# A change to a kernel

A Trainium2 kernel in Tile. Each change is traced through the code before it is run; then its result is given, and at the end why.

## The inputs

From the reference program:

~~~python
D_MODEL = 1024
BATCH = 1
SEQ = 512
DEPTH = 1
ML_HEADS = 4
ML_HEAD_DIM = 128
ML_WIDTH = ML_HEADS * ML_HEAD_DIM
ML_CHUNK = 128
CONV_WIDTH = 4
ATT_Q_HEADS = 8
ATT_KV_HEADS = 2
ATT_HEAD_DIM = 64
ATT_WIDTH = ATT_Q_HEADS * ATT_HEAD_DIM
ATT_KV_WIDTH = ATT_KV_HEADS * ATT_HEAD_DIM
WINDOW = 128
ROPE_THETA = 10000.0
D_MIX = ML_WIDTH + ATT_WIDTH
COL_SIZES = (2 * ML_WIDTH, ML_WIDTH, ML_WIDTH, ML_HEADS, ML_HEADS, ATT_WIDTH, ATT_KV_WIDTH, ATT_KV_WIDTH)
SPLIT_POINTS = tuple(sum(COL_SIZES[:i + 1]) for i in range(len(COL_SIZES) - 1))
D_IN_PROJ = sum(COL_SIZES)
N_GROUPS = 4
EXPERTS_PER_GROUP = 8
N_EXPERTS = N_GROUPS * EXPERTS_PER_GROUP
TOP_K_INNER = 2
D_EXPERT = 256
LN_EPS = 1e-5
ALPHA = (2.0 * DEPTH) ** 0.25
BETA = (8.0 * DEPTH) ** -0.25
kernel_name = "hymba_mlstm_swa_hiermoe_deepnorm"
~~~

The reference program's inputs, by name, type and shape:

~~~text
x: float32 [1, 512, 1024]
w_in: float32 [1, 1024, 2824]
conv_w: float32 [1, 4, 1024]
conv_b: float32 [1, 1024]
mlstm_gate_bias: float32 [1, 2, 4]
mlstm_norm_w: float32 [1, 512]
attn_sinks: float32 [1, 8]
w_out: float32 [1, 1024, 1024]
ln1_w: float32 [1, 1024]
ln1_b: float32 [1, 1024]
w_group_router: float32 [1, 1024, 4]
b_group_router: float32 [1, 4]
w_expert_router: float32 [1, 1024, 32]
b_expert_router: float32 [1, 32]
w_exp_gate: float32 [1, 32, 1024, 256]
w_exp_up: float32 [1, 32, 1024, 256]
w_exp_down: float32 [1, 32, 256, 1024]
ln2_w: float32 [1, 1024]
ln2_b: float32 [1, 1024]
~~~

## The kernel

This version passes the check below. Parts that the changes do not touch are left out, as marked.

~~~python
from itertools import chain
import numpy as np
import concourse.bass as bass
import concourse.tile as tile
from concourse import mybir
from concourse._compat import with_exitstack
from concourse.masks import make_identity
F32 = mybir.dt.float32
F32R = mybir.dt.float32r
BF16 = mybir.dt.bfloat16
F16 = mybir.dt.float16
I32 = mybir.dt.int32
U32 = mybir.dt.uint32
AF = mybir.ActivationFunctionType
OP = mybir.AluOpType
AX = mybir.AxisListType
ENG = mybir.EngineType
T = 512
DM = 1024
NCH = 4
P = 128
DIN = 2824
NE = 32
DE = 256
CAP = 64
NBLK = 48
ALPHA = 2.0 ** 0.25
EPS = 1e-5
BIG = 200000.0
SLOT = 1056
N0, NM, NR, NX = 12, 18, 10, 0
XPAIRS = 1
NV = 2
def ap_of(src, offset, dims):
    return bass.AP(tensor=src.tensor, offset=src.offset + offset, ap=dims)
@with_exitstack
def layer_kernel(ctx, tc, x, w_in, conv_w, conv_b, gate_bias, norm_w, sinks, w_out, ln1_w, ln1_b,
                 w_gr, b_gr, w_er, b_er, w_gate, w_up, w_down, ln2_w, ln2_b, cos_t, sin_t, out,
                 dbg=None):
    nc = tc.nc
    V, A, G, TE, SP = nc.vector, nc.scalar, nc.gpsimd, nc.tensor, nc.sync
    C = ctx.enter_context(tc.tile_pool(name="consts", bufs=1))
    W = ctx.enter_context(tc.tile_pool(name="small", bufs=2))
    PS = ctx.enter_context(tc.tile_pool(name="psum", bufs=1, space=bass.MemoryType.PSUM))
    DR = ctx.enter_context(tc.tile_pool(name="dram", bufs=1, space=bass.MemoryType.DRAM))
    ctx.enter_context(tc.manual_schedule(engines={ENG.SP}))
    pools = {}
    def open_pool(key, n, size, side):
        cm = tc.tile_pool(name=key, bufs=n, side=side, reuse_waits="tile")
        pools[key] = (cm, cm.__enter__(), size)
    def close_pool(key):
        pools.pop(key)[0].__exit__(None, None, None)
    def slot(name, dt=F32, pool="mix"):
        _, p_, n = pools[pool]
        return p_.tile([P, n], dt, tag="s", name=name)
    free = []
    def open_ring(key, n, side):
        open_pool(key, n, DM, side)
        free.extend([key] * n)
    def rslot(name):
        key = free.pop(0)
        return slot(name, pool=key)[:, :DM], key
    open_ring("ring0", N0, "left")
    open_pool("mix", NM, SLOT, "left")
    open_pool("wr", NR, SLOT, "left")
    open_pool("xt", 8, DM, "right")
    def bank(name, n=512, tag="m"):
        return PS.tile([P, n], F32, tag=tag, name=name, bufs={"m": 4, "t": 2, "pj": 2}[tag])
    def show(name, ap):
        if dbg is not None and name in dbg:
            SP.dma_start(dbg[name], ap)
    x2 = x.rearrange("b s d -> (b s) d")
    o2 = out.rearrange("b s d -> (b s) d")
    win = w_in[0]
    yd = DR.tile([2 * T, DM], F32, name="yd")
    COLS = [(2048, 264), (2312, 256), (2568, 256)] + [(256 * i, 256) for i in range(8)]
    raws = {}
    def load_w(i):
        c0, n = COLS[i]
        r = []
        for h in range(2):
            t = slot("wraw", pool="wr")[:, :4 * n].rearrange("p (j n) -> p j n", j=4)
            SP.dma_start(t, ap_of(win, h * 512 * DIN + c0, [[DIN, P], [P * DIN, 4], [1, n]]))
            r.append(t)
        raws[i] = r
    xc = []
    for c in range(NCH):
        t = slot("xc")[:, :DM]
        SP.dma_start(t, x2[c * P:(c + 1) * P])
        xc.append(t)
        if c == 0:
            load_w(0)
    ident = C.tile([P, P], F32, name="ident")
    make_identity(nc, ident)
    def bload(t, src, n):
        G.dma_start(t, ap_of(src, 0, [[0, P], [1, n]]))
        return t
    gbias = bload(C.tile([P, 8], F32, name="gbias"), gate_bias, 8)
    def par(*steps):
        steps = list(steps)
        while steps:
            for g in list(steps):
                if next(g, True):
                    steps.remove(g)
    def split(hi, lo, src, eng=V):
        A.activation(hi, src, AF.Copy)
        eng.tensor_tensor(lo, src, hi, op=OP.subtract)
    def mm3(o, lh, ll, rh, rl, start, stop):
        TE.matmul(o, lh, rh, start=start, stop=False)
        TE.matmul(o, ll, rh, start=False, stop=False)
        TE.matmul(o, lh, rl, start=False, stop=stop)
    def rsqrt(o, v, n):
        G.tensor_scalar(o, v, EPS, None, op0=OP.add)
        G.tensor_tensor(o, o, mhalf[:, 0:n], op=OP.pow)
    def ln_apply(xin, st, w, b, xo):
        mv = W.tile([P, 2], F32, name="lnmv")
        V.bn_aggr(mv, st)
        rs = W.tile([P, 1], F32, name="lnrs")
        rsqrt(rs, mv[:, 1:2], 1)
        for h in range(2):
            hs = slice(h * 512, (h + 1) * 512)
            V.scalar_tensor_tensor(xin[:, hs], xin[:, hs], mv[:, 0:1], w[:, hs], op0=OP.subtract,
                                   op1=OP.mult)
            V.scalar_tensor_tensor(xo[:, hs], xin[:, hs], rs, b[:, hs], op0=OP.mult, op1=OP.add)
    xh = [slot("xh", F32R, "xt").rearrange("p (j n) -> p j n", j=2) for _ in range(4)]
    xl = [slot("xl", F32R, "xt").rearrange("p (j n) -> p j n", j=2) for _ in range(4)]
    def x_t(c):
        for g in range(2):
            p_ = bank("xt", tag="t").rearrange("p (j n) -> p j n", j=4)
            for j in range(4):
                k = g * 4 + j
                TE.transpose(p_[:, j], xc[c][:, k * P:(k + 1) * P], ident)
            for h in range(2):
                q = g * 2 + h
                split(xh[q][:, :, c * P:(c + 1) * P], xl[q][:, :, c * P:(c + 1) * P],
                      p_[:, 2 * h:2 * h + 2])
    ws = {}
    def split_w(i):
        raw = raws.pop(i)
        n = COLS[i][1]
        r = []
        for h in range(2):
            hi = slot("wh", F32R, "wr")[:, :4 * n].rearrange("p (j n) -> p j n", j=4)
            lo = slot("wl", F32R, "wr")[:, :4 * n].rearrange("p (j n) -> p j n", j=4)
            split(hi, lo, raw[h])
            r.append((hi, lo))
        ws[i] = r
    def xs_mm(o, i, c):
        for j in range(8):
            hi, lo = ws[i][j // 4]
            cs = slice(c * P, (c + 1) * P)
            mm3(o, xh[j // 2][:, j % 2, cs], xl[j // 2][:, j % 2, cs], hi[:, j % 4], lo[:, j % 4],
                j == 0, j == 7)
    tq = {}
# ... lines 155 to 157 left out
    gates = C.tile([P, NCH, 8], F32, name="gates")
    def unit_att(i, c):
# ... lines 160 to 167 left out
        elif i == 1:
            A.copy(tq[c][:, off:off + n], p_[:, :n])
        else:
            A.copy(tq[c][:, off:648], p_[:, :648 - off])
            A.copy(av[:, c], p_[:, 648 - off:n])
    qk = [slot("qk")[:, :DM].rearrange("p (j n) -> p j n", j=2) for _ in range(4)]
    def qk_of(m):
        return qk[m // 2][:, m % 2]
    def unit_qk(m):
        i, half = 3 + m // 2, m % 2
# ... lines 178 to 191 left out
        V.scalar_tensor_tensor(qk_of(m), th, 1.0, acc, op0=OP.add, op1=OP.mult)
# ... lines 193 to 196 left out
    def unit_v(i, h):
        hf = i - 7
        p_ = bank("pj", tag="pj").rearrange("p (c n) -> p c n", c=2)
        for a in range(2):
            xs_mm(p_[:, a], i, 2 * h + a)
        A.copy(va[h][:, :, 2 * hf:2 * hf + 2, 0:128], p_.rearrange("p c (h d) -> p c h d", h=2))
    def unit_o(i, h):
        hf = i - 9
        hs = slice(hf * 256, (hf + 1) * 256)
        p_ = bank("pj", tag="pj").rearrange("p (c n) -> p c n", c=2)
        for a in range(2):
            xs_mm(p_[:, a], i, 2 * h + a)
        A.activation(og[h][:, :, hs], p_, AF.Tanh, scale=0.5)
        V.scalar_tensor_tensor(og[h][:, :, hs], og[h][:, :, hs], 1.0,
                               nw[:, None, hs].to_broadcast([P, 2, 256]), op0=OP.add, op1=OP.mult)
# ... lines 212 to 222 left out
        cs = cosd[:, c].rearrange("p (t d) -> p t d", t=2)
# ... lines 224 to 236 left out
    def att_t(c):
        s = rq[c]
        p_ = bank("qt", tag="t").rearrange("p (j n) -> p j n", j=4)
        for j in range(4):
            TE.transpose(p_[:, j], s[:, j * P:(j + 1) * P], ident)
        A.copy(attT[c // 2][:, c % 2], p_)
        p2 = bank("kt", tag="t").rearrange("p (j n) -> p j n", j=4)
        for v in range(2):
            TE.transpose(p2[:, v], s[:, 512 + v * P:512 + (v + 1) * P], ident)
        A.copy(kT[:, :, c * P:(c + 1) * P], p2[:, 0:2])
    def att_s(c, v):
        if v == 0:
            pr[c] = slot("pr")[:, :DM].rearrange("p (h n) -> p h n", h=8)
            den[c] = W.tile([P, 5, 8], F32, name="den")
# ... lines 251 to 282 left out
    def att_p(c, v):
        p_ = bank("pt", tag="t").rearrange("p (h n) -> p h n", h=4)
        for h in range(4):
            TE.transpose(p_[:, h], pr[c][:, 4 * v + h], ident)
        t = slot("pT")[:, :DM].rearrange("p (t h n) -> p t h n", t=2, h=4)
        pT[c, v] = t
        V.tensor_mul(t[:, 1], p_, triu[:, None].to_broadcast([P, 4, P]))
        if c:
            V.tensor_mul(t[:, 0], p_, kprev[:, None].to_broadcast([P, 4, P]))
    def att_o(c):
        p_ = bank("av")
        for t in ((0, 1) if c else (1,)):
            for v in range(2):
                TE.matmul(p_[64 * v:64 * v + 64], av[:, c - 1 + t, 64 * v:64 * v + 64],
                          pT[c, v][:, t].rearrange("p h n -> p (h n)"),
                          start=(t == 0 or c == 0), stop=(t == 1))
        A.copy(attT[c // 2][:, c % 2], p_.rearrange("p (g n) -> p g n", g=4))
# ... lines 300 to 305 left out
    mcol = C.tile([P, 4], F32, name="mcol")
    tok = C.tile([P, 4, NCH, 4], F32, name="tok")
    dec = C.tile([P, NCH, 4], F32, name="dec")
    V.memset(mcol, 0.0)
    def gates_lf():
        f = gates[:, :, 4:8]
        u = W.tile([P, NCH, 4], F32, name="glf")
        V.scalar_tensor_tensor(u, f, -1.0, f, op0=OP.mult, op1=OP.min)
        A.activation(u, u, AF.Exp)
        A.activation(u, u, AF.Ln, bias=1.0)
        V.scalar_tensor_tensor(lfp[:, :, 0:4], f, 0.0, u, op0=OP.min, op1=OP.subtract)
        V.tensor_copy(ip[:, :, 0:4], gates[:, :, 0:4])
    def gates_rows():
        l2 = lfp.rearrange("p c h -> p (c h)")
        p_ = bank("gr", tag="t")
        TE.matmul(p_[:, 0:P], l2, triu, start=True, stop=True)
        TE.matmul(p_[:, P:2 * P], ip.rearrange("p c h -> p (c h)"), ident, start=True, stop=False)
        TE.matmul(p_[:, P:2 * P], l2, ntriu, start=False, stop=True)
        ab, ta = row[0], row[1]
        V.tensor_copy(ab, p_[:, 0:P])
        V.tensor_copy(ta, p_[:, P:2 * P])
        cm = row[2]
        V.tensor_tensor_scan(cm, ta, ta, -3e38, op0=OP.max, op1=OP.max)
        for c in range(NCH - 1):
            r = slice(32 * c, 32 * c + 4)
            V.scalar_tensor_tensor(mcol[32 * c + 32:32 * c + 36, 0:1], cm[r, P - 1:P], mcol[r, 0:1],
                                   ab[r, P - 1:P], op0=OP.max, op1=OP.add)
        V.tensor_scalar(cm, cm, mcol[:, 0:1], None, op0=OP.max)
        V.tensor_scalar(mcol[:, 1:2], cm[:, P - 1:P], -1.0, None, op0=OP.mult)
        V.tensor_tensor(ab, ab, cm, op=OP.add)
        A.activation(row[3], cm, AF.Exp, bias=mcol[:, 0:1], scale=-1.0)
        A.activation(row[4], ab, AF.Exp, scale=-1.0)
        A.activation(row[5], ta, AF.Exp, bias=mcol[:, 1:2])
        A.activation(mcol[:, 2:3], mcol[:, 0:1], AF.Exp, bias=mcol[:, 1:2])
        V.tensor_scalar(cm, cm, -1.0, None, op0=OP.mult)
    def gates_tok():
        p_ = bank("gt", tag="t").rearrange("p (q n) -> p q n", q=4)
        for q, r in enumerate((1, 3, 4, 5)):
            TE.transpose(p_[:, q], row[r], ident)
        V.tensor_copy(tok, p_.rearrange("p q (c h) -> p q c h", c=NCH)[:, :, :, 0:4])
        V.tensor_scalar(tok[:, 3], tok[:, 3], 0.25 * 128.0 ** -0.5, None, op0=OP.mult)
        p2 = bank("gd", tag="t")
        TE.matmul(p2[:, 0:P], mcol[:, 2:3].to_broadcast([P, P]), ident, start=True, stop=True)
        V.tensor_copy(dec, p2[:, 0:P].rearrange("p (c h) -> p c h", c=NCH)[:, :, 0:4])
    st = {}
    hml = {}
    def ml_w(c):
        p_ = bank("mw").rearrange("p (h n) -> p h n", h=4)
        TE.matmul(p_, identb, negm[:, None].to_broadcast([P, 4, P]), start=True, stop=False)
        for h in range(4):
            r = 32 * c + h
            TE.matmul(p_[:, h], ident[:, r:r + 1].to_broadcast([P, P]), row[2], start=False, stop=h == 3)
        st[c] = slot("st")[:, :DM].rearrange("p (t h n) -> p t h n", t=2, h=4)
        for h in range(4):
            A.activation(st[c][:, 0, h], p_[:, h], AF.Exp, bias=tok[:, 0, c, h:h + 1])
    def ml_s(c):
        p_ = bank("ms").rearrange("p (h n) -> p h n", h=4)
        cs = slice(c * P, (c + 1) * P)
        for h in range(4):
            TE.matmul(p_[:, h], qk_of(4 + h)[:, cs], qk_of(h)[:, cs], start=True, stop=True)
        V.scalar_tensor_tensor(st[c][:, 0], p_, 0.25 * 128.0 ** -0.5, st[c][:, 0], op0=OP.mult,
                               op1=OP.mult)
        if c < NCH - 1:
            p2 = bank("mk", tag="t").rearrange("p (h n) -> p h n", h=4)
            for h in range(4):
                TE.transpose(p2[:, h], qk_of(4 + h)[:, cs], ident)
            for h in range(4):
                A.activation(st[c][:, 1, h], p2[:, h], AF.Copy, scale=tok[:, 3, c, h:h + 1])
    def ml_n(c):
        cs = slice(c * P, (c + 1) * P)
        vc = va[c // 2][:, c % 2]
        if c % 2 == 0:
# ... lines 378 to 380 left out
        sm = W.tile([P, 4, 4], F32, name="mls")
        for g in range(2):
            pi = bank("ni")[:, 0:258].rearrange("p (h d) -> p h d", h=2)
            for a in range(2):
                h = 2 * g + a
                TE.matmul(pi[:, a], st[c][:, 0, h], vc[:, h], start=True, stop=True)
            if c:
                pc = bank("nc")[:, 0:258].rearrange("p (h d) -> p h d", h=2)
                for a in range(2):
                    h = 2 * g + a
                    TE.matmul(pc[:, a], qk_of(h)[:, cs], cst[:, h], start=True, stop=True)
                for a in range(2):
                    h = 2 * g + a
                    A.activation(num[:, h], pc[:, a], AF.Copy, scale=tok[:, 1, c, h:h + 1])
                V.tensor_add(num[:, 2 * g:2 * g + 2], num[:, 2 * g:2 * g + 2], pi)
            else:
                A.copy(num[:, 2 * g:2 * g + 2], pi)
        V.scalar_tensor_tensor(sm[:, 0], num[:, :, 128], -1.0, num[:, :, 128], op0=OP.mult, op1=OP.max)
        V.tensor_max(sm[:, 0], sm[:, 0], tok[:, 2, c])
        V.reciprocal(sm[:, 0], sm[:, 0])
        V.tensor_mul(hc, num[:, :, 0:128], sm[:, 0, :, None].to_broadcast([P, 4, P]))
        bs = W.tile([P, 4, 6], F32, name="mlb")
        mv = W.tile([P, 4, 2], F32, name="mlmv")
        for h in range(4):
            V.bn_stats(bs[:, h], hc[:, h])
            V.bn_aggr(mv[:, h], bs[:, h])
        rsqrt(sm[:, 1], mv[:, :, 1], 4)
        for h in range(4):
            V.tensor_scalar(hc[:, h], hc[:, h], mv[:, h, 0:1], sm[:, 1, h:h + 1], op0=OP.subtract,
                            op1=OP.mult)
    def ml_g(c):
        hc = hml[c // 2][:, c % 2].rearrange("p h d -> p (h d)")
        V.tensor_mul(hc, hc, og[c // 2][:, c % 2])
    def ml_c(c):
        vc = va[c // 2][:, c % 2]
        for g in range(2):
            pu = bank("nu")[:, 0:258].rearrange("p (h d) -> p h d", h=2)
            for a in range(2):
                h = 2 * g + a
                TE.matmul(pu[:, a], st[c][:, 1, h], vc[:, h], start=True, stop=True)
            for a in range(2):
                h = 2 * g + a
                if c:
                    V.scalar_tensor_tensor(cst[:, h], cst[:, h], dec[:, c, h:h + 1], pu[:, a],
                                           op0=OP.mult, op1=OP.add)
                else:
                    V.tensor_copy(cst[:, h], pu[:, a])
    def load_part(e, i):
        src = (w_gate, w_up, w_down)[i // 2][0]
        a = src[e] if isinstance(e, int) else src[bass.ds(e, 1)].rearrange("o k n -> (o k) n")
        t, key = rslot("we")
        keys.append(key)
        if i >= 4:
            SP.dma_start(t, a.rearrange("(p j) n -> p j n", p=P)[:, i - 4])
        else:
            t = t.rearrange("p (j n) -> p j n", j=4)
            SP.dma_start(t, a.rearrange("(p j) n -> p j n", p=P)[:, 4 * (i % 2):4 * (i % 2) + 4])
        return t
    keys = []
    def release(p, down):
        free.extend(keys[12 * p + 8:12 * p + 12] if down else keys[12 * p:12 * p + 8])
    loads = [(p, i, b) for p in range(16) for i in range(6) for b in range(2)]
    pairs = {p: ([], []) for p in range(16)}
    def prefetch(n):
        while loads and n > 0:
            p, i, b = loads.pop(0)
            pairs[p][b].append(load_part(2 * p + b, i))
            n -= 1
    def load_pair(es):
        r = ([], [])
        for i in range(6):
            for b in range(2):
                r[b].append(load_part(es[b], i))
        return r
    def need(i):
        if i not in raws:
            load_w(i)
        split_w(i)
    with tc.manual_schedule(engines={ENG.PE, ENG.DVE, ENG.Activation}):
        x_t(0)
        need(0)
        x_t(1)
        for c in range(NCH):
            unit_att(0, c)
            if c < 2:
                x_t(c + 2)
    identb = C.tile([P, P], BF16, name="identb")
    G.tensor_copy(identb, ident)
    onesb = C.tile([P, P], BF16, name="onesb")
    G.memset(onesb, 1.0)
    def tri(name, mult, op, dt=F32, val=1.0, fill=0.0):
        t = C.tile([P, P], F32, name=name) if dt == F32 else W.tile([P, P], F32, name="trif", bufs=1)
        G.memset(t, val)
        G.affine_select(t, t, pattern=[[mult, P]], compare_op=op, fill=fill, base=0,
                        channel_multiplier=-mult)
        if dt == F32:
            return t
        u = C.tile([P, P], dt, name=name)
        G.tensor_copy(u, t)
        return u
    sink = bload(C.tile([P, 8], F32, name="sink"), sinks, 8)
    csn = slot("csn")
# ... lines 483 to 486 left out
    cw = C.tile([P, 4, 8], F32, name="cw")
    for j in range(4):
        G.dma_start(cw[:, j], ap_of(conv_w, j * DM, [[1, P], [P, 8]]))
    cb = C.tile([P, 8], F32, name="cb")
    G.dma_start(cb, ap_of(conv_b, 0, [[1, P], [P, 8]]))
    triu = tri("triu", 1, OP.is_ge)
    ktri = tri("ktri", -1, OP.is_ge, I32)
    negm = tri("negm", 1, OP.is_ge, BF16, val=0.0, fill=-1e30)
    stril = tri("stril", 1, OP.is_gt, BF16)
    ntriu = C.tile([P, P], F32, name="ntriu")
    G.tensor_scalar(ntriu, triu, -1.0, None, op0=OP.mult)
    kprev = C.tile([P, P], F32, name="kprev")
    G.tensor_scalar(kprev, triu, -1.0, 1.0, op0=OP.mult, op1=OP.add)
    nw = bload(csn[:, 512:1024], norm_w, 512)
    G.tensor_scalar(nw, nw, 0.5, None, op0=OP.mult)
    rw = C.tile([P, 8, 36], F32, name="rw")
    G.dma_start(rw[:, :, 0:4], ap_of(w_gr, 0, [[4, P], [4 * P, 8], [1, 4]]))
    G.dma_start(rw[:, :, 4:36], ap_of(w_er, 0, [[32, P], [32 * P, 8], [1, 32]]))
    rb = C.tile([P, 36], F32, name="rb")
    G.dma_start(rb[:, 0:4], ap_of(b_gr, 0, [[0, P], [1, 4]]))
    G.dma_start(rb[:, 4:36], ap_of(b_er, 0, [[0, P], [1, 32]]))
    mhalf = C.tile([P, 4], F32, name="mhalf")
    G.memset(mhalf, -0.5)
    iot = C.tile([P, 2 * P], F32, name="iot")
    G.iota(iot, pattern=[[1, 2 * P]], base=0, channel_multiplier=0, allow_small_or_imprecise_dtypes=True)
    iot64 = C.tile([P, 7], F32, name="iot64")
    G.iota(iot64, pattern=[[64, 7]], base=64, channel_multiplier=0, allow_small_or_imprecise_dtypes=True)
    destc = C.tile([P, NCH, 2], F32, name="destc")
    G.iota(destc, pattern=[[P, NCH], [T, 2]], base=1, channel_multiplier=1,
           allow_small_or_imprecise_dtypes=True)
    for i in (1, 2):
        need(i)
# ... lines 519 to 542 left out
    units += [(i, unit_o, (i, h)) for i in (9, 10) for h in range(2)]
    for u, (i, f, a) in enumerate(units):
        if i not in ws:
            need(i)
# ... lines 547 to 553 left out
    def load_wo(kt):
        t = slot("wo", pool="wr")[:, :DM]
        if kt < 4:
            SP.dma_start(t, wo[kt * P:(kt + 1) * P])
        else:
            for v in range(2):
                SP.dma_start(t[64 * v:64 * v + 64], ap_of(wo, (512 + v * 256 + (kt - 4) * 64) * DM,
                                                          [[DM, 64], [1, DM]]))
        pool = "wr" if kt >= 4 else "wo"
        hi = slot("woh", F32R, pool)[:, :DM]
        lo = slot("wol", F32R, pool)[:, :DM]
        split(hi, lo, t, V if kt >= 4 else G)
        wos[kt] = (hi, lo)
    x1, x1h, x1l, amh, mlm, pys = [], [], [], {}, {}, {}
    def pair_of(d, c, name):
        if c // 2 not in d:
            d[c // 2] = [slot(name, F32R)[:, :DM].rearrange("p (c k n) -> p c k n", c=2, k=4)
                         for _ in range(2)]
        return [t[:, c % 2] for t in d[c // 2]]
    def att_split(c):
        hi, lo = pair_of(amh, c, "ams")
        split(hi, lo, attT[c // 2][:, c % 2])
    def ml_split(c):
        p_ = bank("mt", tag="t").rearrange("p (h n) -> p h n", h=4)
        for h in range(4):
            TE.transpose(p_[:, h], hml[c // 2][:, c % 2, h], ident)
        hi, lo = pair_of(mlm, c, "mls")
        split(hi, lo, p_)
    def out_mm(c, att, halves=(0, 1)):
        hi, lo = pair_of(amh if att else mlm, c, "")
        if att:
            pys[c] = [bank("py", tag="pj" if c == 2 else "m") for _ in range(2)]
        for h in halves:
            hs = slice(h * 512, (h + 1) * 512)
            for k in range(4):
                wh, wl = wos[4 * att + k]
                mm3(pys[c][h], hi[:, k], lo[:, k], wh[:, hs], wl[:, hs], bool(att) and k == 0,
                    not att and k == 3)
    def vec(name, src, t=None):
        t = slot(name)[:, :DM] if t is None else t
        SP.dma_start(t, ap_of(src, 0, [[0, P], [1, DM]]))
        return t
    ohs = C.tile([P, NCH, NE], BF16, name="ohs")
    rsc = slot("rsc")
    oh = rsc[:, 768:1024].rearrange("p (c k e) -> p c k e", c=NCH, k=2)
    rank = C.tile([P, NCH, 2], F32, name="rank")
    idf = C.tile([P, NCH, 2], F32, name="idf")
    cola = C.tile([P, NCH, 2], F32, name="cola")
    cwt = C.tile([P, NCH, 2], F32, name="cwt")
    gl8s = [C.tile([P, 8], F32, name=f"gl8{i}") for i in range(NCH)]
# ... lines 604 to 606 left out
    def norm_a(c, halves=(0, 1)):
        xc_ = x1[c]
        if c not in n1:
            n1[c] = (W.tile([P, 2, 6], F32, name="lnst"), W.tile([P, 4], F32, name="lnmv"))
        s6, mv = n1[c]
        for h in halves:
            hs = slice(h * 512, (h + 1) * 512)
            V.scalar_tensor_tensor(xc_[:, hs], xc_[:, hs], ALPHA, pys[c][h], op0=OP.mult, op1=OP.add)
            V.bn_stats(s6[:, h], xc_[:, hs])
        if 1 in halves:
            V.bn_aggr(mv[:, 0:2], s6)
            rsqrt(mv[:, 2:3], mv[:, 1:2], 1)
# ... lines 619 to 637 left out
    def x1_split(c):
        v = x1[c].rearrange("p (q j) -> p j q", j=8)
        x1h.append(slot("x1h", F32R)[:, :DM].rearrange("p (j q) -> p j q", j=8))
        x1l.append(slot("x1l", F32R)[:, :DM].rearrange("p (j q) -> p j q", j=8))
        split(x1h[c], x1l[c], v, G)
    xts = {}
    def route_t(c):
        xt = slot("x1T")[:, :DM].rearrange("p (j n) -> p j n", j=8)
        xts[c] = xt
        for g in range(2):
            p_ = bank("rt", tag="t").rearrange("p (j n) -> p j n", j=4)
            for j in range(4):
                k = 4 * g + j
                TE.transpose(p_[:, j], x1[c][:, k * P:(k + 1) * P], ident)
            A.copy(xt[:, 4 * g:4 * g + 4], p_)
    pls = {}
    def route_m(c):
        pls[c] = bank("lg")
        for j in range(8):
            TE.matmul(pls[c][:, 0:36], xts[c][:, j], rw[:, j], start=j == 0, stop=j == 7)
    rds = {}
    def route_d(c):
        lg = W.tile([P, 36], F32, name="lg", bufs=4)
# ... lines 661 to 665 left out
        gm = W.tile([P, 8], F32, name="gm", bufs=4)
        gi = W.tile([P, 8], U32, name="gi")
# ... lines 668 to 671 left out
        r = W.tile([P, 12], F32, name="rr", bufs=4)
        V.tensor_copy(r[:, 3:4], gi[:, 0:1])
        yield
        og_ = W.tile([P, 4], F32, name="ohg")
# ... lines 676 to 680 left out
        ev = W.tile([P, 8], F32, name="ev", bufs=4)
        ix = W.tile([P, 8], U32, name="ix")
# ... lines 683 to 687 left out
        yield
        V.tensor_tensor(oh[:, c], iot[:, None, 0:NE].to_broadcast([P, 2, NE]),
                        idf[:, c, :, None].to_broadcast([P, 2, NE]), op=OP.is_equal)
        yield
        V.tensor_add(ohs[:, c], oh[:, c, 0], oh[:, c, 1])
        yield
        rds[c] = (r, gm, ev)
    def route_w(c):
# ... lines 696 to 698 left out
        ex = W.tile([P, 4], F32, name="rex")
# ... lines 700 to 704 left out
        yield
        V.tensor_scalar(r[:, 9:10], r[:, 8:9], 1.0, None, op0=OP.add)
        yield
        V.reciprocal(r[:, 9:10], r[:, 9:10])
# ... lines 709 to 715 left out
    def route_r(c):
        pk = bank("rk")
        TE.matmul(pk[:, 0:NE], stril, ohs[:, c], start=True, stop=c == 0)
        for b in range(c):
            TE.matmul(pk[:, 0:NE], onesb, ohs[:, b], start=False, stop=b == c - 1)
        t2 = W.tile([P, 2, NE], F32, name="rkt")
        V.tensor_mul(t2, oh[:, c], pk[:, None, 0:NE].to_broadcast([P, 2, NE]))
        yield
        V.tensor_reduce(rank[:, c], t2, axis=AX.X, op=OP.add)
        yield
        V.scalar_tensor_tensor(cola[:, c], idf[:, c], float(CAP), rank[:, c], op0=OP.mult, op1=OP.add)
        yield
        u = W.tile([P, 2], F32, name="over")
# ... lines 729 to 731 left out
        yield
    def hot_tiles():
        return (slot("oh")[:, :DM].rearrange("p (c s) -> p c s", c=NCH),
                slot("ohr", F32R)[:, :DM].rearrange("p (c s) -> p c s", c=NCH))
    def hot(ts, c, col):
        V.tensor_scalar(ts[0][:, c], iot, col[:, 0:1], None, op0=OP.is_equal)
        yield
        V.scalar_tensor_tensor(ts[1][:, c], iot, col[:, 1:2], ts[0][:, c], op0=OP.is_equal, op1=OP.add)
        yield
    def pick(p_, j2, o, c, g, n=2):
        for s, w in enumerate((x1h, x1l)):
            TE.matmul(p_[:, j2, 0:P * n], w[c][:, 2 * g + j2], o[:, c, 0:P * n], start=c == 0 and s == 0 and j2 == 0,
                      stop=c == NCH - 1 and s == 1 and j2 == 1)
    def pick_out(xs, p_, g, n=2):
        d = xs[g // 2][:, 2 * (g % 2):2 * (g % 2) + 2, 0:P * n]
        if g % 2:
            V.tensor_copy(d, p_[:, :, 0:P * n])
        else:
            A.copy(d, p_[:, :, 0:P * n])
    def xs_tiles():
        return [slot("xs")[:, :DM].rearrange("p (j n) -> p j n", j=4) for _ in range(2)]
    def hots(p):
        ts, steps = hots_of(p)
        par(steps)
        return ts[1]
    def hots_of(p):
        ts = hot_tiles()
        def steps():
            t = W.tile([P, 8], F32, name="pcol")
            V.tensor_scalar(t, cola.rearrange("p c k -> p (c k)") if p < 16 else q[:, 6], -float(P * p),
                            None, op0=OP.add)
            yield
            for c in range(NCH):
                yield from hot(ts, c, t[:, 2 * c:2 * c + 2])
        return ts, steps()
    def pairs_x(o, n):
        xs = xs_tiles()
        for g in range(4):
            p_ = bank("xp", tag="t").rearrange("p (j n) -> p j n", j=2)
            for j in range(2):
                for c in range(NCH):
                    pick(p_, j, o, c, g, n)
            pick_out(xs, p_, g, n)
        return xs
    oh0 = None
    def first_hot(c):
        nonlocal oh0
        if c == 0:
            oh0 = hot_tiles()
        return hot(oh0, c, cola[:, c])
    xp0 = []
    def first_pick(c):
        if c == 0:
            xp0.extend(bank("xp", tag=t).rearrange("p (j n) -> p j n", j=2) for t in ("pj", "pj", "m", "m"))
        for g in range(4):
            for j in range(2):
                pick(xp0[g], j, oh0[1], c, g)
    NP = 16 + XPAIRS
    def pair_gu(xs, b, wa, wb):
        pg = bank("pg")
        for u in range(2):
            for j in range(8):
                for ab, w in enumerate((wa, wb)):
                    TE.matmul(pg[64 * ab:64 * ab + 64, 256 * u:256 * u + 256],
                              xs[j // 4][:, j % 4, P * b + 64 * ab:P * b + 64 * ab + 64], w[2 * u + j // 4][:, j % 4],
                              start=j == 0, stop=j == 7)
        return pg
    def pair_h(pg):
        h = slot("hid")[:, 0:DE]
        A.activation(h, pg[:, 0:256], AF.Silu)
        V.tensor_mul(h, h, pg[:, 256:512])
        return h
    def dn_mm(h, wa, wb):
        ph = bank("ph", tag="t")[:, 0:256].rearrange("p (j n) -> p j n", j=2)
        hv = h.rearrange("p (q j) -> p j q", j=2)
        for j in range(2):
            TE.transpose(ph[:, j], hv[:, j], ident)
        ht = slot("ht")[:, 0:256].rearrange("p (j n) -> p j n", j=2)
        V.tensor_copy(ht, ph)
        py = [bank("yo"), bank("yo")]
        for u in range(2):
            for j in range(2):
                for ab, w in enumerate((wa, wb)):
                    TE.matmul(py[u][64 * ab:64 * ab + 64], ht[:, j, 64 * ab:64 * ab + 64],
                              w[4 + j][:, 512 * u:512 * u + 512], start=j == 0, stop=j == 1)
        return py
    def put(ys, si):
        G.indirect_dma_start(out=yd[:, :], out_offset=bass.IndirectOffsetOnAxis(ap=si, axis=0),
                             in_=ys, in_offset=None, bounds_check=2 * T - 1, oob_is_err=False)
    def pair_dn(h, wa, wb, si, cs):
        py = dn_mm(h, wa, wb)
        ys = slot("ys")[:, :DM]
        A.activation(ys[:, 0:512], py[0], AF.Copy, scale=cs)
        V.tensor_scalar(ys[:, 512:1024], py[1], cs, None, op0=OP.mult)
        put(ys, si)
    q = C.tile([P, 7, 8], F32, name="slq")
    rk8 = rank.rearrange("p c k -> p (c k)")
    id8 = idf.rearrange("p c k -> p (c k)")
    idxs = C.tile([P, NBLK // 2], I32, name="idxs")
    eid = C.tile([1, 16], I32, name="eid")
    nxp = C.tile([1, 1], I32, name="nxp")
    xcn = C.tile([NE, 10], F32, name="xcn")
    xi = C.tile([P, NE], F32, name="xi")
    xb = C.tile([P, NE], F32, name="xb")
    tv = C.tile([P, 2, NBLK // 2], F32, name="tv")
    cws = C.tile([P, NBLK // 2], F32, name="cws")
    tabs = []
    def slots_a():
        pn = bank("cnt")
        for c in range(NCH):
            TE.matmul(pn[0:NE, 0:1], ohs[:, c], onesb[:, 0:1], start=c == 0, stop=c == NCH - 1)
        V.tensor_copy(xcn[:, 8:9], pn[0:NE, 0:1])
        yield
        V.tensor_scalar(xcn[:, 0:7], iot64[0:NE], xcn[:, 8:9], None, op0=OP.is_lt)
        yield
        V.tensor_reduce(xcn[:, 9:10], xcn[:, 0:7], axis=AX.X, op=OP.add)
        yield
    def slots_b():
        ohr = slot("ohrk")[:, 0:512].rearrange("p (a e) -> p a e", a=8)
        ohb = slot("ohbk")[:, 0:768].rearrange("p (a t e) -> p a t e", a=8, t=2)
        c8 = cwt.rearrange("p c k -> p (c k)")
        tabs.extend((ohr, ohb))
        px = bank("xcum")
        xcb = xcn[:, 9:10].to_broadcast([NE, P])
        TE.matmul(px[:, 0:NE], xcb, triu[0:NE, 0:NE], start=True, stop=True)
        V.tensor_copy(xi, px[:, 0:NE])
        yield
        TE.matmul(px[:, 64:64 + NE], xcb, ident[0:NE, 0:NE], start=True, stop=True)
        V.tensor_sub(xb, xi, px[:, 64:64 + NE])
        yield
        o8 = oh.rearrange("p c k e -> p (c k) e")
        tmp = rsc[:, 0:256].rearrange("p (a e) -> p a e", a=8)
        V.tensor_mul(tmp, o8, xb[:, None].to_broadcast([P, 8, NE]))
        yield
        V.tensor_reduce(q[:, 0], tmp, axis=AX.X, op=OP.add)
        yield
        V.tensor_tensor(tmp[:, :, 0:7], rk8[:, :, None].to_broadcast([P, 8, 7]),
                        iot64[:, None].to_broadcast([P, 8, 7]), op=OP.is_ge)
        yield
        V.tensor_reduce(q[:, 1], tmp[:, :, 0:7], axis=AX.X, op=OP.add)
        yield
        V.scalar_tensor_tensor(q[:, 2], q[:, 1], -64.0, rk8, op0=OP.mult, op1=OP.add)
        yield
        V.scalar_tensor_tensor(q[:, 3], q[:, 1], 31.0, q[:, 0], op0=OP.add, op1=OP.add)
        yield
        V.tensor_sub(q[:, 3], q[:, 3], id8)
# ... lines 878 to 883 left out
        yield
        V.scalar_tensor_tensor(q[:, 6], q[:, 3], float(CAP), q[:, 2], op0=OP.mult, op1=OP.add)
        yield
        V.tensor_tensor(ohr, iot[:, None, 0:CAP].to_broadcast([P, 8, CAP]),
# ... lines 888 to 890 left out
        for i in range(8):
            for t, w in enumerate((d8, c8)):
                V.tensor_scalar(ohb[:, i, t], iot[:, 0:NBLK], q[:, 3, i:i + 1], w[:, i:i + 1],
                                op0=OP.is_equal, op1=OP.mult)
                yield
    def slots_c():
# ... lines 897 to 902 left out
        for h in range(2):
            V.tensor_copy(tv[64 * h:64 * h + 64, 0], pv[:, 0, h])
            V.tensor_copy(cws[64 * h:64 * h + 64], pv[:, 1, h])
        V.tensor_scalar(tv[:, 1], tv[:, 0], 0.0, BIG, op0=OP.is_equal, op1=OP.mult)
        V.scalar_tensor_tensor(tv[:, 1], tv[:, 0], -1.0, tv[:, 1], op0=OP.add, op1=OP.add)
        V.tensor_copy(idxs, tv[:, 1])
        ecm = rsc[0:1, 256:768].rearrange("p (a e) -> p a e", a=16)
        V.tensor_tensor(ecm, xi[0:1, None].to_broadcast([1, 16, NE]),
                        iot[0:1, 0:16, None].to_broadcast([1, 16, NE]), op=OP.is_le)
        ef = C.tile([1, 20], F32, name="ef")
        V.tensor_reduce(ef[:, 0:16], ecm, axis=AX.X, op=OP.add)
        V.tensor_scalar(eid, ef[:, 0:16], float(NE - 1), None, op0=OP.min)
        V.tensor_scalar(ef[:, 16:17], xi[0:1, NE - 1:NE], 0.5, 0.25, op0=OP.mult, op1=OP.add)
        V.tensor_copy(nxp, ef[:, 16:17])
    close_pool("xt")
    open_pool("wo", 8, DM, "right")
# ... lines 919 to 925 left out
    for c in range(NCH):
        x1.append(slot("x1")[:, :DM])
        G.tensor_copy(x1[c][:, 0:1], attT[1][:, 1, 0, 0:1])
        SP.dma_start(x1[c], x2[c * P:(c + 1) * P])
    l1w, l1b = vec("l1w", ln1_w), vec("l1b", ln1_b)
    free.extend(["mix"] * NX)
# ... lines 932 to 941 left out
    norm_a(0)
    par(norm_b(0))
    out_mm(1, 0)
    ml_split(3)
    out_mm(3, 1)
    norm_a(1)
    par(norm_b(1))
    close_pool("wr")
    open_ring("ring1", NR, "left")
    prefetch(NR)
    xs = xs_tiles()
    with tc.manual_schedule(engines={ENG.PE, ENG.DVE, ENG.Pool}):
        route_t(0)
        out_mm(2, 0)
        route_m(0)
        x1_split(0)
        norm_a(2)
        par(norm_b(2), route_d(0))
        route_t(1)
        out_mm(3, 0, (0,))
        x1_split(1)
        route_m(1)
        norm_a(3, (0,))
        par(route_d(1), chain(route_r(0), first_hot(0)))
        out_mm(3, 0, (1,))
        norm_a(3, (1,))
        route_t(2)
        route_m(2)
        par(norm_b(3))
        x1_split(2)
        first_pick(0)
        route_t(3)
        par(route_d(2), chain(route_r(1), first_hot(1)))
        route_m(3)
        x1_split(3)
        par(route_r(2))
        par(route_d(3), first_hot(2))
        first_pick(1)
        first_pick(2)
        par(route_r(3))
        par(first_hot(3))
        first_pick(3)
        for g in range(4):
            pick_out(xs, xp0[g], g)
        par(slots_a())
        pg = pair_gu(xs, 0, *pairs[0])
        hn, steps = hots_of(2)
        hn = hn[1]
        par(slots_b(), *[route_w(c) for c in range(NCH)], steps)
        hs01 = [pair_h(pg)]
        hs01.append(pair_h(pair_gu(xs, 1, *pairs[1])))
        slots_c()
    close_pool("wo")
    open_ring("ring2", 8, "right")
    prefetch(8)
    for n, t in (("idxs", idxs), ("eid", eid), ("cwt", cwt), ("idf", idf), ("rank", rank)):
        show(n, t)
    zt = slot("zt")[:, :DM]
    G.memset(zt, 0.0)
    put(zt, idxs[:, 16:17])
    tok16 = C.tile([P, 4], F32, name="tok16")
    V.tensor_scalar(tok16[:, 0:1], tv[:, 0, 16:17], T + 0.5, -float(T), op0=OP.is_gt, op1=OP.mult)
    V.scalar_tensor_tensor(tok16[:, 0:1], tv[:, 0, 16:17], -1.0, tok16[:, 0:1], op0=OP.add, op1=OP.add)
    V.tensor_scalar(tok16[:, 1:2], tok16[:, 0:1], -2.0 * P, None, op0=OP.add)
    nx = nc.values_load(nxp[0:1, 0:1], min_val=0, max_val=8)
    prev = None
    for p in range(16):
        release(p, False)
        if p:
            release(p - 1, True)
        if p + 2 < 16:
            while loads and free:
                prefetch(1)
        elif p == 14:
            pairs[16] = load_pair([SP.value_load(eid[0:1, k:k + 1], min_val=0, max_val=NE - 1)
                                   for k in range(2)])
        wa, wb = pairs.pop(p)
        h = hs01[p] if p < 2 else pair_h(pair_gu(xs, p % 2, wa, wb))
        if p % 2:
            xs = pairs_x(hn, min(2, NP - p - 1))
            if p + 3 < NP:
                hn = hots(p + 3)
        if prev:
            pair_dn(*prev)
        prev = (h, wa, wb, idxs[:, p:p + 1], cws[:, p:p + 1])
    pair_dn(*prev)
    release(15, False)
    release(15, True)
    def dyn_hot():
        ts = hot_tiles()
        for c in range(NCH):
            par(hot(ts, c, dcol[:, 2 * c:2 * c + 2]))
        return ts[1]
    def dyn_pair(it):
        ig = W.tile([P, 1], I32, name="dig")
        V.tensor_copy(ig, idxs[:, bass.ds(it + 16, 1)])
        cs = W.tile([P, 1], F32, name="dcs")
        V.tensor_copy(cs, cws[:, bass.ds(it + 16, 1)])
        V.tensor_scalar(dcol, dcol, -float(P), None, op0=OP.add)
        ws2 = load_pair([SP.value_load(eid[0:1, bass.ds(it * 2 + i, 1)], min_val=0, max_val=NE - 1)
                         for i in range(2)])
        pair_dn(pair_h(pair_gu(pairs_x(dyn_hot(), 1), 0, *ws2)), *ws2, ig, cs)
    dcol = C.tile([P, 8], F32, name="dcol")
    V.tensor_scalar(dcol, q[:, 6], -float(P * (NP - 1)), None, op0=OP.add)
    with tc.For_i(XPAIRS, nx, 1) as it:
        dyn_pair(it)
    release(17, False)
    release(17, True)
    ya = [[rslot("ya")[0] for _ in range(2)] for _ in range(NCH)]
    for c in range(NCH):
        for k in range(2):
            SP.dma_start(ya[c][k], yd[k * T + c * P:k * T + (c + 1) * P])
        if c == 0:
            l2w, l2b = vec("l2w", ln2_w, rslot("l2w")[0]), vec("l2b", ln2_b, rslot("l2b")[0])
    wa, wb = pairs.pop(16)
    py = dn_mm(pair_h(pair_gu(xs, 0, wa, wb)), wa, wb)
    oh2 = slot("oh2", F32R)[:, 0:T]
    for i in range(2):
        V.tensor_scalar(oh2[:, 256 * i:256 * i + 256], iot, tok16[:, i:i + 1], None, op0=OP.is_equal)
    yh, yl = slot("yh", F32R)[:, :DM], slot("yl", F32R)[:, :DM]
    for u in range(2):
        us = slice(512 * u, 512 * u + 512)
        A.activation(yh[:, us], py[u], AF.Copy, scale=cws[:, 16:17])
        V.scalar_tensor_tensor(yl[:, us], py[u], cws[:, 16:17], yh[:, us], op0=OP.mult, op1=OP.subtract)
    xa = []
    for c in range(NCH):
        z = slot("xa")[:, :DM]
        xa.append(z)
        v = z.rearrange("p (q j) -> p j q", j=8)
        G.tensor_add(v, x1h[c].bitcast(F32), x1l[c].bitcast(F32))
        for h in range(2):
            hs = slice(h * 512, (h + 1) * 512)
            p_ = bank("zc")
            for s, t in enumerate((yh, yl)):
                TE.matmul(p_, oh2[:, c * P:(c + 1) * P], t[:, hs], start=s == 0, stop=s == 1)
            V.scalar_tensor_tensor(z[:, hs], z[:, hs], ALPHA, p_, op0=OP.mult, op1=OP.add)
    for c in range(NCH):
        z = xa[c]
        s6 = W.tile([P, 2, 6], F32, name="lnst")
        for k in range(2):
            for h in range(2):
                hs = slice(h * 512, (h + 1) * 512)
                V.tensor_add(z[:, hs], z[:, hs], ya[c][k][:, hs])
                if k:
                    V.bn_stats(s6[:, h], z[:, hs])
        mv = W.tile([P, 4], F32, name="lnmv")
        V.bn_aggr(mv[:, 0:2], s6)
        rsqrt(mv[:, 2:3], mv[:, 1:2], 1)
        V.tensor_scalar(mv[:, 3:4], mv[:, 2:3], mv[:, 0:1], -1.0, op0=OP.mult, op1=OP.mult)
        for h in range(2):
# ... lines 1092 to 1094 left out
            G.tensor_add(z[:, hs], z[:, hs], l2b[:, hs])
        SP.dma_start(o2[c * P:(c + 1) * P], z)
    close_pool("ring2")
    close_pool("ring1")
    close_pool("mix")
    close_pool("ring0")
_INS = ["x", "w_in", "conv_w", "conv_b", "mlstm_gate_bias", "mlstm_norm_w", "attn_sinks", "w_out",
        "ln1_w", "ln1_b", "w_group_router", "b_group_router", "w_expert_router", "b_expert_router",
        "w_exp_gate", "w_exp_up", "w_exp_down", "ln2_w", "ln2_b"]
def rope_tables():
    half = 32
    inv = (np.float32(10000.0) ** (-np.arange(half, dtype=np.float32) / np.float32(half))).astype(np.float32)
    ang = np.arange(T, dtype=np.float32)[:, None] * inv[None, :]
    c, s = np.cos(ang).astype(np.float32), np.sin(ang).astype(np.float32)
    return (np.ascontiguousarray(np.concatenate([c, c], 1)),
            np.ascontiguousarray(np.concatenate([-s, s], 1)))
def kernel(**inputs):
    import concourse.bacc as bacc
    from concourse.bass_utils import run_bass_kernel_spmd
    nc = bacc.Bacc("TRN2", target_bir_lowering=False, num_devices=1)
    arrays, args = {}, []
    named = [(n, np.ascontiguousarray(inputs[n])) for n in _INS]
    named += list(zip(("rope_cos", "rope_sin"), rope_tables()))
    for name, a in named:
        arrays[f"in_{name}"] = a
        args.append(nc.dram_tensor(f"in_{name}", a.shape, mybir.dt.from_np(a.dtype),
                                   kind="ExternalInput").ap())
    args.append(nc.dram_tensor("out_0", (1, T, DM), F32, kind="ExternalOutput").ap())
    with tile.TileContext(nc) as tc:
        layer_kernel(tc, *args)
    r = run_bass_kernel_spmd(nc, [arrays], core_ids=[0])
    return r.results[0]["out_0"]
~~~

## The check

Each version is built for the chip and then run in the instruction-level simulator with its race detector on. The run must end, and the outputs must be finite and agree with the reference within bounds. A version can fail by a data race, a semaphore race, a deadlock, NaN or inf, wrong values, a read of memory that it has not written, or a refusal by the build. The simulator fills memory that was never written with NaN and refuses most reads of bytes that still belong to an earlier tile. Tile gives a tile its slot at its first write; tiles of one tag take their slots in the order in which the code first writes them, while other ready work may be reordered; a deadlock over slots is found when the kernel is built.

## Change 1, to the kernel above

~~~diff
--- before.py
+++ after.py
@@ -31,6 +31,7 @@
 N0, NM, NR, NX = 12, 18, 10, 0
 XPAIRS = 1
 NV = 2
+LP = 15
 def ap_of(src, offset, dims):
     return bass.AP(tensor=src.tensor, offset=src.offset + offset, ap=dims)
 @with_exitstack
@@ -425,16 +426,17 @@
                                            op0=OP.mult, op1=OP.add)
                 else:
                     V.tensor_copy(cst[:, h], pu[:, a])
-    def load_part(e, i):
+    def part(e, i):
         src = (w_gate, w_up, w_down)[i // 2][0]
         a = src[e] if isinstance(e, int) else src[bass.ds(e, 1)].rearrange("o k n -> (o k) n")
+        a = a.rearrange("(p j) n -> p j n", p=P)
+        return a[:, i - 4] if i >= 4 else a[:, 4 * (i % 2):4 * (i % 2) + 4]
+    def load_part(e, i):
         t, key = rslot("we")
         keys.append(key)
-        if i >= 4:
-            SP.dma_start(t, a.rearrange("(p j) n -> p j n", p=P)[:, i - 4])
-        else:
+        if i < 4:
             t = t.rearrange("p (j n) -> p j n", j=4)
-            SP.dma_start(t, a.rearrange("(p j) n -> p j n", p=P)[:, 4 * (i % 2):4 * (i % 2) + 4])
+        SP.dma_start(t, part(e, i))
         return t
     keys = []
     def release(p, down):
@@ -801,7 +803,7 @@
         A.activation(h, pg[:, 0:256], AF.Silu)
         V.tensor_mul(h, h, pg[:, 256:512])
         return h
-    def dn_mm(h, wa, wb):
+    def dn_mm(h, wt):
         ph = bank("ph", tag="t")[:, 0:256].rearrange("p (j n) -> p j n", j=2)
         hv = h.rearrange("p (q j) -> p j q", j=2)
         for j in range(2):
@@ -809,21 +811,25 @@
         ht = slot("ht")[:, 0:256].rearrange("p (j n) -> p j n", j=2)
         V.tensor_copy(ht, ph)
         py = [bank("yo"), bank("yo")]
-        for u in range(2):
-            for j in range(2):
-                for ab, w in enumerate((wa, wb)):
+        for j in range(2):
+            for ab in range(2):
+                w = wt(ab, 4 + j)
+                for u in range(2):
                     TE.matmul(py[u][64 * ab:64 * ab + 64], ht[:, j, 64 * ab:64 * ab + 64],
-                              w[4 + j][:, 512 * u:512 * u + 512], start=j == 0, stop=j == 1)
+                              w[:, 512 * u:512 * u + 512], start=j == 0, stop=j == 1)
         return py
     def put(ys, si):
         G.indirect_dma_start(out=yd[:, :], out_offset=bass.IndirectOffsetOnAxis(ap=si, axis=0),
                              in_=ys, in_offset=None, bounds_check=2 * T - 1, oob_is_err=False)
-    def pair_dn(h, wa, wb, si, cs):
-        py = dn_mm(h, wa, wb)
+    def finish(py, si, cs):
         ys = slot("ys")[:, :DM]
         A.activation(ys[:, 0:512], py[0], AF.Copy, scale=cs)
         V.tensor_scalar(ys[:, 512:1024], py[1], cs, None, op0=OP.mult)
         put(ys, si)
+    def held(*w):
+        return lambda ab, i: w[ab][i]
+    def pair_dn(h, wa, wb, si, cs):
+        finish(dn_mm(h, held(wa, wb)), si, cs)
     q = C.tile([P, 7, 8], F32, name="slq")
     rk8 = rank.rearrange("p c k -> p (c k)")
     id8 = idf.rearrange("p c k -> p (c k)")
@@ -1003,7 +1009,43 @@
     V.tensor_scalar(tok16[:, 0:1], tv[:, 0, 16:17], T + 0.5, -float(T), op0=OP.is_gt, op1=OP.mult)
     V.scalar_tensor_tensor(tok16[:, 0:1], tv[:, 0, 16:17], -1.0, tok16[:, 0:1], op0=OP.add, op1=OP.add)
     V.tensor_scalar(tok16[:, 1:2], tok16[:, 0:1], -2.0 * P, None, op0=OP.add)
-    nx = nc.values_load(nxp[0:1, 0:1], min_val=0, max_val=8)
+    def dyn_hot():
+        ts = hot_tiles()
+        for c in range(NCH):
+            par(hot(ts, c, dcol[:, 2 * c:2 * c + 2]))
+        return ts[1]
+    def dyn_gu(xs, es):
+        pg = bank("pg")
+        for u in range(2):
+            for ab in range(2):
+                for g in range(2):
+                    w = slot("wd")[:, :DM].rearrange("p (j n) -> p j n", j=4)
+                    SP.dma_start(w, part(es[ab], 2 * u + g))
+                    for j in range(4):
+                        TE.matmul(pg[64 * ab:64 * ab + 64, 256 * u:256 * u + 256],
+                                  xs[g][:, j, 64 * ab:64 * ab + 64], w[:, j], start=g + j == 0,
+                                  stop=g + j == 4)
+        return pg
+    def dyn_pair(it):
+        ig = W.tile([P, 1], I32, name="dig")
+        V.tensor_copy(ig, idxs[:, bass.ds(it + 16, 1)])
+        cs = W.tile([P, 1], F32, name="dcs")
+        V.tensor_copy(cs, cws[:, bass.ds(it + 16, 1)])
+        V.tensor_scalar(dcol, dcol, -float(P), None, op0=OP.add)
+        es = [SP.value_load(eid[0:1, bass.ds(it * 2 + i, 1)], min_val=0, max_val=NE - 1)
+              for i in range(2)]
+        h = pair_h(dyn_gu(pairs_x(dyn_hot(), 1), es))
+        def wd(ab, j):
+            w = slot("wd")[:, :DM]
+            SP.dma_start(w, part(es[ab], j))
+            return w
+        finish(dn_mm(h, wd), ig, cs)
+    dcol = C.tile([P, 8], F32, name="dcol")
+    def dyn_loop():
+        V.tensor_scalar(dcol, q[:, 6], -float(P * (NP - 1)), None, op0=OP.add)
+        nx = nc.values_load(nxp[0:1, 0:1], min_val=0, max_val=8)
+        with tc.For_i(XPAIRS, nx, 1) as it:
+            dyn_pair(it)
     prev = None
     for p in range(16):
         release(p, False)
@@ -1024,29 +1066,11 @@
         if prev:
             pair_dn(*prev)
         prev = (h, wa, wb, idxs[:, p:p + 1], cws[:, p:p + 1])
+        if p == LP:
+            dyn_loop()
     pair_dn(*prev)
     release(15, False)
     release(15, True)
-    def dyn_hot():
-        ts = hot_tiles()
-        for c in range(NCH):
-            par(hot(ts, c, dcol[:, 2 * c:2 * c + 2]))
-        return ts[1]
-    def dyn_pair(it):
-        ig = W.tile([P, 1], I32, name="dig")
-        V.tensor_copy(ig, idxs[:, bass.ds(it + 16, 1)])
-        cs = W.tile([P, 1], F32, name="dcs")
-        V.tensor_copy(cs, cws[:, bass.ds(it + 16, 1)])
-        V.tensor_scalar(dcol, dcol, -float(P), None, op0=OP.add)
-        ws2 = load_pair([SP.value_load(eid[0:1, bass.ds(it * 2 + i, 1)], min_val=0, max_val=NE - 1)
-                         for i in range(2)])
-        pair_dn(pair_h(pair_gu(pairs_x(dyn_hot(), 1), 0, *ws2)), *ws2, ig, cs)
-    dcol = C.tile([P, 8], F32, name="dcol")
-    V.tensor_scalar(dcol, q[:, 6], -float(P * (NP - 1)), None, op0=OP.add)
-    with tc.For_i(XPAIRS, nx, 1) as it:
-        dyn_pair(it)
-    release(17, False)
-    release(17, True)
     ya = [[rslot("ya")[0] for _ in range(2)] for _ in range(NCH)]
     for c in range(NCH):
         for k in range(2):
@@ -1054,7 +1078,7 @@
         if c == 0:
             l2w, l2b = vec("l2w", ln2_w, rslot("l2w")[0]), vec("l2b", ln2_b, rslot("l2b")[0])
     wa, wb = pairs.pop(16)
-    py = dn_mm(pair_h(pair_gu(xs, 0, wa, wb)), wa, wb)
+    py = dn_mm(pair_h(pair_gu(xs, 0, wa, wb)), held(wa, wb))
     oh2 = slot("oh2", F32R)[:, 0:T]
     for i in range(2):
         V.tensor_scalar(oh2[:, 256 * i:256 * i + 256], iot, tok16[:, i:i + 1], None, op0=OP.is_equal)
~~~

### Trace

1. The hunks, in order.
- `LP = 15`: a new constant.
- `part` is split out of `load_part`: DRAM access patterns of `w_gate`, `w_up`, `w_down`; ring slots as before.
- `dn_mm(h, wt)`: weights come through a callback; loop order becomes j, ab, u over two PSUM tiles "yo" of tag "m". `finish`, `held` and `pair_dn` are regrouped.
- `dyn_hot`, `dyn_pair` and the tile `dcol` move up; `nx`, the first write of `dcol` and the `For_i` go into the new `dyn_loop`. New `dyn_gu` and `wd` load weights into `slot("wd")`, pool "mix", tag "s", `NM` = 18 slots.
- `dyn_loop()` is called at `p == LP`, before the last `pair_dn(*prev)`.
- The old loop and `release(17, ...)` go, which touches `free` and `keys`.
- The last `dn_mm` takes `held(wa, wb)`.

2. Does `part` give the same slices? For i = 0 it gives `[:, 0:4]` of gate viewed [128, 8, 256], for i = 3 `[:, 4:8]` of up, for i = 5 `[:, 1]` of down viewed [128, 2, 1024]. These equal the old expressions, and the destinations are [128, 4, 256] and [128, 1024].

3. Does the new order in `dn_mm` break an accumulation group? Issue order: j=0, ab=0 writes `py[0][0:64]` and `py[1][0:64]` with start; j=0, ab=1 writes partitions 64:128 of both with start; j=1 repeats with `start=j == 0` false. `py[0]` and `py[1]` are separate 512-column tiles. The Trainium skill, "PSUM — Partial Sum Buffer", says a first matmul clears the written-bits only over its bank and the quadrants it writes. ab=1 covers quadrants 2 and 3 and leaves the bits of quadrants 0 and 1 set, so j=1 adds. `wt(ab, 4 + j)` through `held` returns `w[ab][4 + j]`, the old operand.

4. Are the flags of `dyn_gu` right? For each (u, ab): g=0, j=0 has `g + j == 0`, and no other trip does; `g + j == 4` holds only at g=1, j=3, since g=0 reaches 3. That is 8 matmuls per group, run back to back. u=1 starts in columns 256:512 after u=0 has ended on those quadrants; it clears bits and keeps the data. `xs[g][:, j]` with `part(es[ab], 2 * u + g)` pairs the same K-slices as `xs[j // 4][:, j % 4]` with `w[2 * u + j // 4]` at b=0. Operands are fp32 in SBUF, the output fp32 in PSUM.

5. Who writes the moved reads first? `slots_b` writes `q[:, 6]`; `slots_c` writes `nxp`, `eid`, `idxs` and (`V.tensor_copy(cws[...], pv[:, 1, h])`) `cws`, all before the `p` loop. `dyn_loop` writes `dcol` before `For_i`. Each `wd` tile is filled by its `SP.dma_start` ahead of its matmuls. The `put` of pair 15 now follows the loop's puts; every put indexes by its own column of `idxs`, and the `ya` loads come after both.

6. Does `free` still cover the tail? The rings hold 12 + 10 + 8 = 30 keys. Pairs 0 to 16 take 12 each and pairs 0 to 15 return 12 each, so after `release(15, True)` `free` holds 30 − 12 = 18. The tail pops 8 `ya`, `l2w` and `l2b`, 10 in all. Pair 16's weights and pair 15's four down parts stay live across the loop in ring pools, which the body no longer touches.

7. PSUM in the body: tag "t" tiles `xp` and `ph` are evacuated in turn; tag "m" takes `pg` and two `yo`, 3 of 4 banks. The `py` of pair 14 are read by `finish` before the loop. No shortage here.

8. Which "mix" tiles hold a slot across the loop? Written before it and read in it or after it:
- `x1h[0..3]`, `x1l[0..3]`: 8, read by `pick` in the body and by `G.tensor_add(v, x1h[c]...)` at the end.
- `xs` from `pairs_x(hn, 1)` at p=15: 2, read by `pair_gu(xs, 0, wa, wb)` after the loop.
- `hid` of pair 15: 1, new, read by `pair_dn(*prev)` after the loop.
- `rsc`: its printed readers, the last of them `slots_b` and `slots_c`, are earlier.
That is 11 held, 18 − 11 = 7 left.

9. How many "mix" tiles does the body create? `dyn_hot`: `oh`, `ohr` (2). `pairs_x`: 2 `xs`. `dyn_gu`: u × ab × g = 8 `wd`. `pair_h`: `hid`. `dn_mm`: `ht` and j × ab = 4 `wd`. `finish`: `ys`. Total 2 + 2 + 8 + 1 + 1 + 4 + 1 = 19. The passing body had 7 against 18 − 10 = 8 free, so none of its tiles had to take a slot of another body tile. Now 19 tiles must pass through 7 slots.

10. Can the rotation finish? First writes follow code order within tag "s". `oh` and `ohr` take slots 1 and 2, `xs` 3 and 4. `oh` is free after the last `hot` step, `ohr` after the last `pick`. `wd` 1 to 3 take slots 5 to 7, `wd` 4 and 5 the two of `oh` and `ohr`. `wd` 6 needs `wd` 1 released, which needs four matmuls reading `xs[0]` and `wd` 1, both written earlier. `wd` 7 and 8 follow likewise. `hid` needs a slot of `wd` 4 or later, and reads `pg` after all 4 × 8 = 32 matmuls. `ht` comes next; the down `wd` 9 to 12 are written after `ht` in code, so they cannot take the slot it needs. `wd` 9's two matmuls read `ht` and `wd` 9 only. `ys` is last and finds released slots. Every wait points at a reader whose inputs precede the waiting write.

11. Does the fixed order on SP close a cycle? `manual_schedule(engines={ENG.SP})` keeps SP's DMAs in code order. In the body SP issues two `value_load`s, then 12 loads, each waiting only on work that comes before it in code. Ahead of the loop, SP's last loads are pair 16's, whose keys came from `release` calls at p ≤ 14, with readers traced before the loop. The `ya` loads sit behind the loop and take keys of pair 15's down parts only once its matmuls are done.

12. Is slot reuse inside a `For_i` body honoured by the build? The printed lines of the passing kernel show it for PSUM: `pairs_x` opens four "xp" tiles and `dn_mm` a "ph" on 2 bufs of tag "t". For the SBUF pool with `reuse_waits="tile"` the Trainium skill does not say. By the count of step 10 the demand can be met, at most `xs`, `xs`, `wd` at once in `dyn_gu`, or `ht`, `wd` in `dn_mm`.

13. Weighing. Steps 2 to 7 leave values, PSUM flags and ring keys sound. The riskiest new access is the DMA into the sixth `wd` tile, which must take the slot of an earlier body tile while 11 of 18 "mix" slots stay held. It is closed by the line `TE.matmul(pg[...], xs[g][:, j, ...], w[:, j], ...)` placed directly after each load, which ends that tile's life before later loads depend on it. A slot deadlock at build is the possible fault; no printed line makes it certain. The forecast is a pass.

Verdict before the run: it passes the check (chance of passing: 66 in 100).

### Result

The version deadlocked.

~~~text
DeadlockException: Deadlock detected!
Tile oh_4952 (needed by I-4917, BassTileLoopBlock from kernel.py::1047) is waiting for a slot of tag 's' of pool 'mix' (bufs=18); only 11 of that tag's slots are held (by hid_4804, x1h_2485, x1h_2546, x1h_2638, x1h_2715, x1l_2486, x1l_2547, x1l_2639, x1l_2716, xs_4807, xs_4808), but this control-flow block can't start until as many are free as its body uses.
If the tiles on a line above must be live at the same time, raise bufs= for their tag or give some of them another tag.
  line 1147, in kernel: with tile.TileContext(nc) as tc:
~~~

## Trying a fix

The message refuses the `For_i` block before it starts. Eleven of the 18 slots of tag "s" in pool "mix" are held across it: eight `x1h`/`x1l`, two `xs` and pair 15's `hid`. The body creates 19 "mix" tiles, 12 of them `slot("wd")`, and only 7 slots are free. Rotation inside the body does not lower the demand at the door. The two `slot("wd")` lines set it off. Without them `oh`, `ohr`, two `xs`, `hid`, `ht` and `ys` make exactly 7. The 12 weight tiles need slots free before entry. The rings have 30, of which pair 16 holds 12 and pair 15's down parts 4, leaving 14. `load_part` takes such keys, so each load can stay beside its matmuls, with no new SBUF as a larger `NM` would need.

~~~diff
--- before.py
+++ after.py
@@ -1020,6 +1020,5 @@
             for ab in range(2):
                 for g in range(2):
-                    w = slot("wd")[:, :DM].rearrange("p (j n) -> p j n", j=4)
-                    SP.dma_start(w, part(es[ab], 2 * u + g))
+                    w = load_part(es[ab], 2 * u + g)
                     for j in range(4):
                         TE.matmul(pg[64 * ab:64 * ab + 64, 256 * u:256 * u + 256],
@@ -1037,7 +1036,5 @@
         h = pair_h(dyn_gu(pairs_x(dyn_hot(), 1), es))
         def wd(ab, j):
-            w = slot("wd")[:, :DM]
-            SP.dma_start(w, part(es[ab], j))
-            return w
+            return load_part(es[ab], j)
         finish(dn_mm(h, wd), ig, cs)
     dcol = C.tile([P, 8], F32, name="dcol")
@@ -1047,4 +1044,6 @@
         with tc.For_i(XPAIRS, nx, 1) as it:
             dyn_pair(it)
+        release(17, False)
+        release(17, True)
     prev = None
     for p in range(16):
~~~

The block then asks for 7 "mix" slots with 7 free, and for 12 ring slots whose keys are among the 14 already released. Pair 15's gate and up tiles have their last readers before the loop. `release(17, ...)` returns the 12 new keys, so the ten tail tiles pop real ones ahead of the duplicates from the second `release(15, False)`. The margin in "mix" is zero, and an order fault over the weights held across the block could still appear. Chance of passing: 85 in 100.

The patched version passed the check.

The run confirms that `LP = 15` builds and passes once the body asks "mix" for 7 slots with 7 free; it was not run on a chip. The patch cures the fault for the check. It gives up the change's weights in "mix": all 12 now occupy ring slots, leaving 2 of the 14 keys. That ties the loop to `p == 15`: with `LP = 14` the printed lines leave only 2 entries in `free`, and the third `load_part` of the body would pop from an empty list. `release(15, False)` after the `p` loop still returns pair 15's gate and up keys a second time, a place to mend.

## Why change 1 failed

The rule comes from the message: a loop block starts only when its pool tag has as many slots free as the body uses beyond those that its tiles already hold. The message does not print that demand; it is likely one slot per tile, up to `bufs`. Before the change, the body's weights lay in ring pools and its 7 "mix" tiles had 8 slots free.

On a chip. The build stops while the instructions are being ordered, so no program exists and nothing reaches a chip.

The trace in hindsight. Steps 8 and 9 hold: 11 tiles held, 7 slots free, 19 body tiles.

Step 10 went wrong. "`wd` 6 needs `wd` 1 released" treats the body as straight-line code that may rotate through whatever slots are left.

Step 12 tested that assumption against tag "t", where five tiles share 2 bufs. No printed "t" tile is held across the loop, so that body likely has every slot of its tag at entry. The case says nothing about a tag with 11 slots held, and "the demand can be met" was false. Step 13 then called the access "closed".

Step 9 held the warning: 7 tiles against 8 free slots had become 19 against 7. The patched version brings the count back to 7 against 7.

Step 6 missed that `release(15, False)` runs both at p=15 and after the `p` loop. `free` then has 26 entries for 18 free slots. The ten tail pops come before the duplicates, so the duplicates do no harm here. Step 11 supposed that the `ya` loads take the keys of pair 15's down parts; the ten pops end before those keys.

To carry over. When a change adds pool tiles to a `For_i` body or moves the loop, count per tag the tiles the body creates and compare that with `bufs` minus the tiles live across the loop. Where tiles of the tag are held across the loop, a short lifetime for each body tile may not be enough to excuse a count above the free slots, as it was not here.
